# Filler matmuls placed in the TensorE's predicted idle gaps, with the two-bank PSUM tile flattened to one free dimension to make room for them

A Trainium2 kernel in Tile, reviewed for correctness before it was run.

## The reference

~~~python
import math
import jax, jax.numpy as jnp
from jax import lax
import numpy as np
D_MODEL = 1024
BATCH = 1
SEQ = 512
DEPTH = 2
DEC_BATCH = 1
DEC_SEQ = 64
PAST_LEN = 512
CHUNK = 64
C_CONV = D_MODEL // 2
CONV_WIDTH = 31
HEAD_DIM = 64
N_HEADS = (D_MODEL // 2) // HEAD_DIM
N_KV_HEADS = 2
GROUP = N_HEADS // N_KV_HEADS
ATTN_WIDTH = N_HEADS * HEAD_DIM
MIX_WIDTH = C_CONV + ATTN_WIDTH
N_IDX_HEADS = 8
IDX_DIM = 64
TOPK_MAX = 256
ROPE_THETA = 10000.0
QUERY_BLOCK = 128
D_FF = -(-8 * D_MODEL // (3 * 256)) * 256
IN_DIM = 2 * C_CONV + (N_HEADS + 2 * N_KV_HEADS) * HEAD_DIM + N_IDX_HEADS * IDX_DIM + IDX_DIM + N_IDX_HEADS
ALPHA = (2 * DEPTH) ** 0.25
BETA = (8 * DEPTH) ** -0.25
ATTN_SCALE = HEAD_DIM ** -0.5
IDX_SCALE = IDX_DIM ** -0.5
IDX_HEAD_SCALE = N_IDX_HEADS ** -0.5
LN_EPS = 1e-5
kernel_name = "hybrid_conv_dsa_stream_step"
def layer_norm(x, g, b):
    xf = x.astype(jnp.float32)
    mu = jnp.mean(xf, axis=-1, keepdims=True)
    var = jnp.mean(jnp.square(xf - mu), axis=-1, keepdims=True)
    y = (xf - mu) * lax.rsqrt(var + LN_EPS) * g.astype(jnp.float32) + b.astype(jnp.float32)
    return y.astype(x.dtype)
def rope(x, pos):
    half = x.shape[-1] // 2
    inv = ROPE_THETA ** (-jnp.arange(half, dtype=jnp.float32) / half)
    ang = pos.astype(jnp.float32)[:, None] * inv[None, :]
    cos = jnp.cos(ang)[None, :, None, :]
    sin = jnp.sin(ang)[None, :, None, :]
    xf = x.astype(jnp.float32)
    x1, x2 = xf[..., :half], xf[..., half:]
    return jnp.concatenate([x1 * cos - x2 * sin, x2 * cos + x1 * sin], axis=-1).astype(x.dtype)
def conv_mixer(u, conv_state, conv_w, conv_b, ln_g, ln_b):
    full = jnp.concatenate([conv_state.astype(u.dtype), u], axis=1)
    y = lax.conv_general_dilated(full, conv_w[:, None, :].astype(u.dtype), window_strides=(1,),
                                 padding='VALID', dimension_numbers=('NWC', 'WIO', 'NWC'),
                                 feature_group_count=C_CONV) + conv_b
    y = jax.nn.silu(layer_norm(y, ln_g, ln_b))
    return y, full[:, -(CONV_WIDTH - 1):]
def dsa_attention(q, k, v, qi, ki, wi, q_pos, topk):
    B, T = q.shape[0], q.shape[1]
    S = k.shape[1]
    qb = min(QUERY_BLOCK, T)
    nb = T // qb
    key_chunk = jnp.arange(S, dtype=jnp.int32) // CHUNK
    ki32 = ki.astype(jnp.float32)
    bidx = jnp.arange(B)[:, None, None]
    def block(args):
        q_b, qi_b, wi_b, pos_b = args
        q_chunk = pos_b // CHUNK
        admit = key_chunk[None, :] <= q_chunk[:, None]
        dots = jnp.einsum('bqhd,bsd->bqhs', qi_b.astype(jnp.float32), ki32) * IDX_SCALE
        score = jnp.einsum('bqh,bqhs->bqs', wi_b.astype(jnp.float32), jax.nn.relu(dots))
        score = jnp.where(admit[None], score, -jnp.inf)
        _, idx = lax.top_k(score, topk)
        valid = (idx // CHUNK) <= q_chunk[None, :, None]
        kg = k[bidx, idx].astype(jnp.float32)
        vg = v[bidx, idx].astype(jnp.float32)
        qg = q_b.reshape(B, qb, N_KV_HEADS, GROUP, HEAD_DIM).astype(jnp.float32)
        logits = jnp.einsum('bqgrd,bqkgd->bqgrk', qg, kg) * ATTN_SCALE
        logits = jnp.where(valid[:, :, None, None, :], logits, -jnp.inf)
        p = jax.nn.softmax(logits, axis=-1)
        o = jnp.einsum('bqgrk,bqkgd->bqgrd', p, vg)
        return o.reshape(B, qb, ATTN_WIDTH).astype(q.dtype)
    def split(a):
        return jnp.moveaxis(a.reshape((B, nb, qb) + a.shape[2:]), 1, 0)
    out = lax.map(block, (split(q), split(qi), split(wi), q_pos.reshape(nb, qb)))
    return jnp.moveaxis(out, 0, 1).reshape(B, T, ATTN_WIDTH)
def trunk_layer(x, conv_state, k_past, v_past, ki_past,
                w_in, conv_w, conv_b, cln_g, cln_b, w_o, ln1_g, ln1_b,
                w_gate_up, w_down, ln2_g, ln2_b):
    B, T, _ = x.shape
    past = k_past.shape[1]
    pos = jnp.arange(T, dtype=jnp.int32) + past
    sizes = (C_CONV, C_CONV, ATTN_WIDTH, N_KV_HEADS * HEAD_DIM, N_KV_HEADS * HEAD_DIM,
             N_IDX_HEADS * IDX_DIM, IDX_DIM, N_IDX_HEADS)
    points = [sum(sizes[:i + 1]) for i in range(len(sizes) - 1)]
    h = x @ w_in
    a, g, q, k, v, qi, ki, wi = jnp.split(h, points, axis=-1)
    u = a * jax.nn.sigmoid(g)
    conv_out, new_conv = conv_mixer(u, conv_state, conv_w, conv_b, cln_g, cln_b)
    q = rope(q.reshape(B, T, N_HEADS, HEAD_DIM), pos)
    k = rope(k.reshape(B, T, N_KV_HEADS, HEAD_DIM), pos)
    v = v.reshape(B, T, N_KV_HEADS, HEAD_DIM)
    qi = rope(qi.reshape(B, T, N_IDX_HEADS, IDX_DIM), pos)
    ki = rope(ki[:, :, None, :], pos)[:, :, 0]
    wi = wi * IDX_HEAD_SCALE
    k_all = jnp.concatenate([k_past.astype(k.dtype), k], axis=1)
    v_all = jnp.concatenate([v_past.astype(v.dtype), v], axis=1)
    ki_all = jnp.concatenate([ki_past.astype(ki.dtype), ki], axis=1)
    topk = min(TOPK_MAX, k_all.shape[1] // 4)
    attn_out = dsa_attention(q, k_all, v_all, qi, ki_all, wi, pos, topk)
    mix = jnp.concatenate([conv_out, attn_out], axis=-1) @ w_o
    x = layer_norm(ALPHA * x + mix, ln1_g, ln1_b)
    gate, up = jnp.split(x @ w_gate_up, 2, axis=-1)
    ffn = (jax.nn.silu(gate) * up) @ w_down
    x = layer_norm(ALPHA * x + ffn, ln2_g, ln2_b)
    return x, k, v, ki, new_conv
def setup_inputs(seed: int = 0) -> dict:
    key = jax.random.key(seed)
    ks = jax.random.split(key, 20)
    def nrm(k, shape, s):
        return jax.random.normal(k, shape, jnp.float32) * s
    return {
        "x_prompt": nrm(ks[0], (BATCH, SEQ, D_MODEL), 1.0),
        "x_sample": nrm(ks[1], (DEC_BATCH, DEC_SEQ, D_MODEL), 1.0),
        "cache_k": nrm(ks[2], (DEPTH, DEC_BATCH, PAST_LEN, N_KV_HEADS, HEAD_DIM), 1.0),
        "cache_v": nrm(ks[3], (DEPTH, DEC_BATCH, PAST_LEN, N_KV_HEADS, HEAD_DIM), 1.0),
        "cache_k_idx": nrm(ks[4], (DEPTH, DEC_BATCH, PAST_LEN, IDX_DIM), 1.0),
        "state_conv": nrm(ks[5], (DEPTH, DEC_BATCH, CONV_WIDTH - 1, C_CONV), 0.5),
        "w_in": nrm(ks[6], (DEPTH, D_MODEL, IN_DIM), D_MODEL ** -0.5),
        "conv_w": nrm(ks[7], (DEPTH, CONV_WIDTH, C_CONV), CONV_WIDTH ** -0.5),
        "conv_b": nrm(ks[8], (DEPTH, C_CONV), 0.02),
        "conv_ln_g": 1.0 + nrm(ks[9], (DEPTH, C_CONV), 0.02),
        "conv_ln_b": nrm(ks[10], (DEPTH, C_CONV), 0.02),
        "w_o": nrm(ks[11], (DEPTH, MIX_WIDTH, D_MODEL), MIX_WIDTH ** -0.5 * BETA),
        "ln1_g": 1.0 + nrm(ks[12], (DEPTH, D_MODEL), 0.02),
        "ln1_b": nrm(ks[13], (DEPTH, D_MODEL), 0.02),
        "w_gate_up": nrm(ks[14], (DEPTH, D_MODEL, 2 * D_FF), D_MODEL ** -0.5),
        "w_down": nrm(ks[15], (DEPTH, D_FF, D_MODEL), D_FF ** -0.5 * BETA),
        "ln2_g": 1.0 + nrm(ks[16], (DEPTH, D_MODEL), 0.02),
        "ln2_b": nrm(ks[17], (DEPTH, D_MODEL), 0.02),
    }
def reference(x_prompt, x_sample, cache_k, cache_v, cache_k_idx, state_conv,
              w_in, conv_w, conv_b, conv_ln_g, conv_ln_b, w_o, ln1_g, ln1_b,
              w_gate_up, w_down, ln2_g, ln2_b):
    Bp = x_prompt.shape[0]
    dt = x_prompt.dtype
    empty_kv = jnp.zeros((Bp, 0, N_KV_HEADS, HEAD_DIM), dt)
    empty_ki = jnp.zeros((Bp, 0, IDX_DIM), dt)
    zero_conv = jnp.zeros((Bp, CONV_WIDTH - 1, C_CONV), dt)
    hp, hs = x_prompt, x_sample
    kp, vp, kip, cp = [], [], [], []
    ksl, vsl, kisl, csl = [], [], [], []
    for l in range(DEPTH):
        w = (w_in[l], conv_w[l], conv_b[l], conv_ln_g[l], conv_ln_b[l], w_o[l],
             ln1_g[l], ln1_b[l], w_gate_up[l], w_down[l], ln2_g[l], ln2_b[l])
        hp, k1, v1, ki1, c1 = trunk_layer(hp, zero_conv, empty_kv, empty_kv, empty_ki, *w)
        hs, k2, v2, ki2, c2 = trunk_layer(hs, state_conv[l], cache_k[l], cache_v[l], cache_k_idx[l], *w)
        kp.append(k1); vp.append(v1); kip.append(ki1); cp.append(c1)
        ksl.append(k2); vsl.append(v2); kisl.append(ki2); csl.append(c2)
    return (hp, hs,
            jnp.stack(kp), jnp.stack(vp), jnp.stack(kip), jnp.stack(cp),
            jnp.stack(ksl), jnp.stack(vsl), jnp.stack(kisl), jnp.stack(csl))
_drawn_inputs = setup_inputs
def setup_inputs(seed=0):
    import zlib
    import numpy as np
    out = dict(_drawn_inputs(seed))
    spreads = {}
    factors = {'conv_b': 6.432, 'conv_ln_g': 8.0, 'conv_ln_b': 8.0, 'cache_k': 2.758}
    for name, (base, spread) in spreads.items():
        noise = np.random.default_rng([zlib.crc32(name.encode()), seed]).standard_normal(out[name].shape)
        drawn = base * np.exp(spread * noise) if base else spread * noise
        out[name] = __import__('jax').numpy.asarray(drawn.astype(out[name].dtype))
    for name, factor in factors.items():
        out[name] = (out[name] * factor).astype(out[name].dtype)
    return out
~~~

## The kernel before

This version passed the check below.

Parts that the change does not touch are left out, as marked.

~~~python
import heapq
import math
import re
import numpy as np
import concourse.bass as bass
import concourse.tile as tile
from concourse import mybir
from concourse._compat import with_exitstack
F32 = mybir.dt.float32
F32R = mybir.dt.float32r
AF = mybir.ActivationFunctionType
OP = mybir.AluOpType
PSUM = bass.MemoryType.PSUM
P = 128
D = 1024
KD = D // P
NP = 512
NS = 64
T = NP + NS
HT = T // 2
DEPTH = 2
PAST = 512
CC = 512
NCT = CC // P
CW = 31
PAD = CW - 1
HD = 64
NH = 8
IH = 8
DFF = 2816
NF = DFF // P
FH = NF // 2
LN_EPS = 1e-5
ALPHA = (2 * DEPTH) ** 0.25
ATTN_SCALE = HD ** -0.5
IDX_SCALE = HD ** -0.5
IDX_HEAD_SCALE = IH ** -0.5
TOPK_P = 128
TOPK_S = 144
NEG = -1e30
NOT_ADMITTED = -1e38
TAKEN = -3e38
TAKEN_BELOW = -2e38
PH = 8
CB = P // PH
PADS = 32 // PH
CIN = (NP + NS) // PH + 2 * PADS
COUT = CIN - PADS
CJ = 40 // PH
I_S = NP // PH + PADS
UW = PH * CIN
CWID = PH * COUT
O_CB, O_CG, O_CBE = 0, NCT * PH, NCT * PH + NCT
O_G1 = NCT * PH + 2 * NCT
O_B1, O_G2, O_B2 = O_G1 + KD, O_G1 + 2 * KD, O_G1 + 3 * KD
NPRM = O_G1 + 4 * KD
T_QI, T_GA, T_Q, T_K, T_V = 0, 4, 12, 16, 17
KW_M = HD + IH
PARTS = (8, 8, 6)
GA_FIRST = 2
SEL = ((128, 64, 192), (192, 128, 320), (320, 128, 448), (448, 128, 576))
FEED, CONVLN, TOPK, ATT1, TOPK2, ATT, CONV, NEXT = 0, 180000, 200000, 250000, 270000, 300000, 500, 1000000
class View:
    def __init__(self, tile, part, idx, real, runs=None):
        self.tile, self.part, self.idx, self.real, self._runs = tile, part, idx, real, runs
    def _new(self, part, idx, step):
        return View(self.tile, part, idx, lambda: step(self.real()), None if idx is not None else self.runs())
    def runs(self):
        if self._runs is None:
            i = np.unique(self.idx)
            cut = np.flatnonzero(np.diff(i) > 1)
            self._runs = list(zip(i[np.r_[0, cut + 1]].tolist(), (i[np.r_[cut, len(i) - 1]] + 1).tolist()))
        return self._runs
    def columns(self):
        return sum(b - a for a, b in self.runs()) if self.idx is None else self.idx.size
    def __getitem__(self, key):
        key = key if isinstance(key, tuple) else (key,)
        if self.idx is None:
            return self._new(self.part, None, lambda ap: ap[key])
        a, b, _ = key[0].indices(self.part[1] - self.part[0])
        return self._new((self.part[0] + a, self.part[0] + b), self.idx[key[1:]], lambda ap: ap[key])
    def rearrange(self, pattern, **sizes):
        sides = [[t.strip("()").split() for t in re.findall(r"\([^)]*\)|\S+", s)] for s in pattern.split("->")]
        step = lambda ap: ap.rearrange(pattern, **sizes)
        if sides[0][0] != sides[1][0] or len(sides[0][0]) > 1:
            return self._new(self.part, None, step)
        known, flat = dict(sizes), []
        for names, n in zip(sides[0][1:], self.idx.shape):
            rest = math.prod(known[x] for x in names if x in known)
            known.update({x: n // rest for x in names if x not in known})
            flat += names
        x = self.idx.reshape([known[x] for x in flat])
        x = x.transpose([flat.index(n) for names in sides[1][1:] for n in names])
        return self._new(self.part, x.reshape([math.prod(known[n] for n in names) for names in sides[1][1:]]), step)
    def bitcast(self, dt):
        return self._new(self.part, self.idx, lambda ap: ap.bitcast(dt))
    def unsqueeze(self, d):
        return self._new(self.part, np.expand_dims(self.idx, d - 1), lambda ap: ap.unsqueeze(d))
    def to_broadcast(self, shape):
        return self._new(self.part, np.broadcast_to(self.idx, shape[1:]), lambda ap: ap.to_broadcast(shape))
    def meets(self, part, runs):
# ... lines 102 to 108 left out
class Held:
    def __init__(self, pool, shape, dt, tag, name, bufs):
        self.pool, self.shape, self.dt, self.tag, self.name, self.bufs = pool, list(shape), dt, tag, name, bufs
        self.place, self.ap, self.left, self.end, self.seen, self.turn = None, None, 0, 0.0, [], None
class Pool_:
    def __init__(self, pool, bufs, in_turn):
        self.pool, self.bufs, self.in_turn, self.count = pool, bufs, in_turn, {}
    def tile(self, shape, dt, tag=None, name=None, bufs=None):
        t = Held(self.pool, shape, dt, tag or name, name, bufs or self.bufs)
        if self.in_turn or t.tag in IN_TURN:
# ... lines 119 to 121 left out
IN_TURN = ("pt", "a", "p", "r", "w", "tap")
class Op:
    __slots__ = ("engines", "method", "args", "kw", "prio", "cost", "table", "nbytes", "waits", "next", "tiles", "done", "seq", "generate")
class Recorder:
    def __init__(self, plan, *engines):
        self.plan, self.engines = plan, engines
    def __getattr__(self, method):
        return lambda *a, **k: self.plan.record(self.engines, method, a, k)
TABLES = {AF.Exp: "exp", AF.Silu: "silu", AF.Sigmoid: "sigmoid", AF.Sqrt: "sqrt"}
HOP, TABLE_LOAD, TABLE_LEAD = 0.2, 1.283, 0
class Plan:
# ... lines 133 to 138 left out
    def pool(self, ctx, name, bufs=1, in_turn=False, **kw):
        pool = ctx.enter_context(self.tc.tile_pool(name=name, bufs=1, **kw))
# ... lines 141 to 144 left out
        return Pool_(pool, bufs, in_turn)
    def record(self, engines, method, args, kw):
        op = Op()
        op.engines, op.method, op.args, op.kw, op.prio, op.seq = engines, method, args, kw, self.prio, len(self.ops)
        self.prio += 1
        op.next, op.done, op.table, op.nbytes, op.tiles, waits = [], None, None, 0, {}, set()
        views = [(v, i == 0) for i, v in enumerate(args) if isinstance(v, View)]
        views += [(v, n == "accum_out") for n, v in kw.items() if isinstance(v, View)]
        for v, write in views:
            t = v.tile
            op.tiles[id(t)] = t
            for who, part, runs, wrote in t.seen:
                if (write or wrote) and who is not op and v.meets(part, runs):
                    waits.add(who)
        for v, write in views:
            t = v.tile
            if write:
                t.seen = [x for x in t.seen if x[0] is op or not v.covers(x[1], x[2])]
            t.seen.append((op, v.part, v.runs(), write))
        op.waits = waits
        for t in op.tiles.values():
            t.left += 1
        op.cost = {e: self.price(e, op, views) for e in engines}
        self.ops.append(op)
    def price(self, engine, op, views):
        if op.method == "dma_start":
            v = views[0][0]
# ... lines 172 to 200 left out
        return 0.15 + n * (0.0033 if op.method == "tensor_copy" else 0.0021)
    def schedule(self):
        names = ("tensor", "vector", "scalar", "gpsimd", "sync")
        free = dict.fromkeys(names, 0.0)
        soon, ready = {e: [] for e in names}, {e: [] for e in names}
        places, parked, when, turns = {}, {}, {}, {}
        left = {op.seq: len(op.waits) for op in self.ops}
        dma = 0.0
        table, order = None, []
        def offer(op, t, engines=None):
            for e in engines or op.engines:
                heapq.heappush(soon[e], (t, op.prio, op.seq, op))
        def place(t):
            key = (id(t.pool), t.tag)
            ring = places.setdefault(key, [0.0] * t.bufs)
            i = min(range(t.bufs), key=ring.__getitem__)
            return key, i, ring[i] if t.turn in (None, turns.get(key, 0)) else math.inf
        for op in self.ops:
            for w in op.waits:
                w.next.append(op)
            if not op.waits:
                offer(op, 0.0)
        while len(order) < len(self.ops):
# ... lines 224 to 244 left out
            if len(op.engines) > 1:
                o = next(x for x in op.engines if x != e)
                if max(free[o], now) + op.cost[o] < now + op.cost[e]:
                    offer(op, max(free[o], now) + 0.01, (e,))
                    offer(op, now, (o,))
                    continue
            if e == "scalar" and op.table not in (None, table):
                near = [x for x in ready[e] if x[2].done is None and x[2].table in (None, table)
                        and x[0] < op.prio + TABLE_LEAD and all(t.place is not None or place(t)[2] <= now
                                                                for t in x[2].tiles.values())]
                if near:
                    heapq.heappush(ready[e], (op.prio, op.seq, op))
                    op = min(near)[2]
            new = [(t, *place(t)) for t in op.tiles.values() if t.place is None]
            late = max(new, key=lambda x: x[3], default=None)
            if late and late[3] > now:
                if late[3] < math.inf:
                    offer(op, late[3], (e,))
                else:
                    parked.setdefault(late[1], []).append((op, e))
                continue
            for t, key, i, _ in new:
                t.place = i
                places[key][i] = math.inf
                turns[key] = turns.get(key, 0) + 1
            free[e] = now + op.cost[e]
            if e == "scalar" and op.table not in (None, table):
                free[e] += TABLE_LOAD
                table = op.table
            end = free[e]
            if op.method == "dma_start":
                free[e] = now + op.generate
                dma = max(dma, free[e] + 0.65) + op.nbytes / 360e3
                end = dma + 0.7
            op.done = (now, end, e)
            order.append(op)
            for t in op.tiles.values():
                t.left -= 1
                t.end = max(t.end, end)
                if not t.left:
                    key = (id(t.pool), t.tag)
                    places[key][t.place] = t.end + HOP
                    for x, on in parked.pop(key, ()):
                        offer(x, t.end + HOP, (on,))
            for x in op.next:
                hop = 0.0 if x.engines == op.engines == ("tensor",) else 0.06 if x.engines == op.engines else HOP
                when[x.seq] = max(when.get(x.seq, 0.0), end + hop)
                left[x.seq] -= 1
                if not left[x.seq]:
                    offer(x, when[x.seq])
        return order
    def issue(self):
        nc = self.tc.nc
        take = lambda v: v.real() if isinstance(v, View) else v
        with self.tc.manual_schedule():
            for op in self.schedule():
                for t in op.tiles.values():
                    if t.ap is None:
                        tag = f"{t.tag}.{t.place}"
                        t.ap = t.pool.tile(t.shape, t.dt, tag=tag, name=t.name, bufs=1)
                engine = getattr(nc, op.done[2])
                getattr(engine, op.method)(*map(take, op.args), **{k: take(v) for k, v in op.kw.items()})
@with_exitstack
def stream_step(ctx, tc, ins, outs):
    ctx.enter_context(tc.nc.allow_low_precision(reason="float32r parts"))
    nc = Plan(tc)
    const = nc.pool(ctx, "const")
    state = nc.pool(ctx, "state")
    wp = nc.pool(ctx, "wp", 4)
    slot = nc.pool(ctx, "slot", in_turn=True)
    work = nc.pool(ctx, "work", 2)
    small = nc.pool(ctx, "small", 4)
    pb = nc.pool(ctx, "pb", 3, space=PSUM)
    pw = nc.pool(ctx, "pw", space=PSUM)
    dram = nc.pool(ctx, "dram", 2, space=bass.MemoryType.DRAM)
    X = state.tile([P, KD, T], F32, name="X")
    XH = state.tile([P, KD, T], F32R, name="XH")
    XL = state.tile([P, KD, T], F32R, name="XL")
    cos = const.tile([P, T], F32, name="cos")
    sin = const.tile([P, T], F32, name="sin")
    ident = const.tile([P, P], F32, name="ident")
    ones = const.tile([P, P], F32, name="ones")
    bias0 = const.tile([P, P], F32, name="bias0")
    eyes = const.tile([P, CB], F32, name="eyes")
    H = (slice(0, HT), slice(HT, T))
    class at:
        def __init__(self, p):
            self.p = p
        def __enter__(self):
            self.old = nc.prio
            nc.prio = self.p
        def __exit__(self, *a):
            nc.prio = self.old
    def f(x):
        return x.bitcast(F32)
    BANKS = {"b": 3, "a": 2, "p": 1}
    def bank(name, tag="b"):
        return pb.tile([P, 512], F32, tag=tag, name=name, bufs=BANKS[tag])
    def wide(name):
        return pw.tile([P, 2, 512], F32, tag="w", name=name)
    def sl(i, name, shape=(P, T), dt=F32R):
        return slot.tile(list(shape), dt, tag=f"s{i}", name=name)
    def tmp(name, tag, n=T, bufs=2):
        return work.tile([P, n], F32, tag=tag, name=name, bufs=bufs)
    def probs(name):
        return tmp(name, "r", T, 3)
    for h in range(2):
        for k in range(0, KD, 2):
            nc.sync.dma_start(X[:, k:k + 2, H[h]], ins["xT"][:, k:k + 2, H[h]])
    nc.sync.dma_start(cos, ins["cos"])
    nc.sync.dma_start(sin, ins["sin"])
    nc.sync.dma_start(ident, ins["ident"])
    nc.sync.dma_start(eyes, ins["eyes"])
    nc.gpsimd.memset(ones, 1.0)
    nc.gpsimd.memset(bias0, 0.0)
    nc.gpsimd.memset(bias0[0:64, 64:128], NEG)
    for h in range(2):
        for k in range(KD):
            nc.scalar.activation(XH[:, k, H[h]], X[:, k, H[h]], AF.Copy)
            nc.vector.tensor_sub(XL[:, k, H[h]], X[:, k, H[h]], f(XH[:, k, H[h]]))
    def weight(src, n):
        raw = wp.tile([P, KD * P], F32, tag="raw", name="raw", bufs=2)
        hi = wp.tile([P, KD * P], F32R, tag="whi", name="whi")
        lo = wp.tile([P, KD * P], F32R, tag="wlo", name="wlo")
        nc.sync.dma_start(raw[:, :n], src)
        nc.scalar.activation(hi[:, :n], raw[:, :n], AF.Copy)
        nc.either.tensor_sub(lo[:, :n], raw[:, :n], f(hi[:, :n]))
        return hi, lo
    def products(ws, rhs, order="each", ms=None, cols=None, tags="ba", take=None):
        nk = len(rhs)
        ms = ms or [P] * len(ws)
        cols = cols or [H] * len(ws)
        out = [[None, None] for _ in ws]
        def mm3(i, k, h):
            hi, lo = ws[i]
            m, c = ms[i], cols[i][h]
            for j, (a, b) in enumerate(((hi, 0), (hi, 1), (lo, 0))):
                nc.tensor.matmul(out[i][h][:m, :c.stop - c.start], a[:, k * m:(k + 1) * m], rhs[k][b][:, c],
                                 start=(k == 0 and j == 0), stop=(k == nk - 1 and j == 2))
        if order == "each":
            for i in range(len(ws)):
                for h in range(len(cols[i])):
                    out[i][h] = bank("prod", tags[h])
                    for k in range(nk):
                        mm3(i, k, h)
        else:
            for h in range(2):
                for i in range(len(ws)):
                    out[i][h] = bank("prod", ("bbb", "aap")[h][i])
                steps = [(i, k) for i in range(len(ws)) for k in range(nk)]
                if order == "first":
                    steps.sort(key=lambda x: x[1])
                for i, k in steps:
                    mm3(i, k, h)
                if take:
                    for i in range(len(ws)):
                        take(i, h, out[i][h])
        return out
    xs = [(XH[:, k, :], XL[:, k, :]) for k in range(KD)]
    class Moments:
        def __init__(self, s1, s2, count, n, tiles, dst):
            self.s, self.count, self.n, self.tiles, self.dst = (s1, s2), count, n, tiles, dst
            self.m = n // tiles
        def stats(self):
            m, tiles, count = self.m, self.tiles, self.count
            ps = wide("stats")
            for b, c in ((0, 496), (1, 504)):
                for i in range(tiles):
                    nc.tensor.matmul(ps[:m, 0, c + i:c + i + 1], self.s[b][:, i * m:(i + 1) * m], ones[:, 0:1],
                                     start=True, stop=True)
            self.st = st = small.tile([P, 2, 8], F32, tag="st", name="st", bufs=2)
            msq = small.tile([P, 8], F32, tag="msq", name="msq", bufs=2)[:m, :tiles]
            nmu, rstd = st[:m, 0, :tiles], st[:m, 1, :tiles]
            nc.vector.tensor_scalar(nmu, ps[:m, 0, 496:496 + tiles], -1.0 / count, None, op0=OP.mult)
            nc.vector.tensor_mul(msq, nmu, nmu)
            nc.vector.scalar_tensor_tensor(rstd, ps[:m, 0, 504:504 + tiles], 1.0 / count, msq,
                                           op0=OP.mult, op1=OP.subtract)
            nc.vector.tensor_scalar(rstd, rstd, 0.0, LN_EPS, op0=OP.max, op1=OP.add)
            nc.scalar.activation(rstd, rstd, AF.Sqrt)
            nc.vector.reciprocal(rstd, rstd)
        def spread(self, b):
            m, tiles, n, dst = self.m, self.tiles, self.n, self.dst[b]
            per = tiles if tiles == 3 else tiles // 2
            ps = wide("spread")
            for i in range(tiles):
                nc.tensor.matmul(ps[:, i // per, (i % per) * m:(i % per + 1) * m],
                                 self.st[:m, b, i:i + 1].to_broadcast([m, P]), ident[:m, :m], start=True, stop=True)
            if tiles > per:
                nc.scalar.activation(dst.rearrange("p (a b) -> p a b", a=2), ps[:, :, :n // 2], AF.Copy)
            else:
                nc.scalar.activation(dst, ps[:, 0, :n], AF.Copy)
    class Sums:
        def __init__(self):
            self.s1 = slot.tile([P, UW], F32, tag="u0", name="s1")[:, :T]
            self.s2 = slot.tile([P, UW], F32, tag="u1", name="s2")[:, :T]
        def add(self, m, h, last=False):
            x = X[:, m, H[h]]
            a, b = self.s1[:, H[h]], self.s2[:, H[h]]
            if m == 0:
                ps = bank("shift")
                nc.tensor.matmul(ps[:, :HT], ones, x, start=True, stop=True)
                nc.vector.scalar_tensor_tensor(x, ps[:, :HT], -1.0 / P, x, op0=OP.mult, op1=OP.add)
                if h == 0:
                    self.c = slot.tile([P, UW], F32, tag="u2", name="shift")[:, :T]
                nc.scalar.activation(self.c[:, H[h]], ps[:, :HT], AF.Copy, scale=-1.0 / P)
                nc.gpsimd.tensor_copy(a, x)
                nc.scalar.activation(b, x, AF.Square)
                return
            eng = nc.vector if last else nc.gpsimd
            sq = probs("sq")[:, :HT]
            nc.scalar.activation(sq, x, AF.Square)
            eng.tensor_add(a, a, x)
            eng.tensor_add(b, b, sq)
        def norm(self, prm, og, ob, h, last):
            x = lambda k: X[:, k, H[h]]
            nmu, rstd = dst = [tmp(x, x, HT) for x in ("nmu", "rstd")]
            mo = Moments(self.s1[:, H[h]], self.s2[:, H[h]], D, HT, 3, dst)
            mo.stats()
            mo.spread(0)
            mo.spread(1)
            for k in range(KD):
                nc.vector.tensor_add(x(k), x(k), nmu)
                nc.vector.tensor_mul(x(k), x(k), rstd)
                nc.scalar.activation(x(k), x(k), AF.Identity, scale=prm[:, og + k:og + k + 1],
                                     bias=prm[:, ob + k:ob + k + 1])
                if last:
                    nc.sync.dma_start(outs["y"][:, k, H[h]], x(k))
                else:
                    nc.scalar.activation(XH[:, k, H[h]], x(k), AF.Copy)
                    nc.either.tensor_sub(XL[:, k, H[h]], x(k), f(XH[:, k, H[h]]))
    def residual(prm, wsrc, nk, rhs, og, ob, alpha, last=False):
        s = Sums()
        def take(m, h, ps):
            x = X[:, m, H[h]]
            if m == 0:
# ... lines 480 to 490 left out
        warm = small.tile([P, 1], F32, tag="warm", name="warm", bufs=2)
# ... lines 492 to 498 left out
        products(ws, rhs, "last", take=finish)
    def rope(ps, rows=P, cols=H):
        a = cols[0].start
        h = tmp("rope_h", "rope_h")[:, :T - a]
# ... lines 503 to 512 left out
        nc.vector.tensor_mul(h, h, cos[:, a:])
        nc.gpsimd.tensor_mul(hs, hs, sin[:, a:])
        nc.vector.tensor_add(h, h, hs)
        return h
    def parts(x, hi, lo, eng=None):
        nc.scalar.activation(hi, x, AF.Copy)
        (eng or nc.vector).tensor_sub(lo, x, f(hi))
        return hi, lo
    LO, UP = slice(0, 64), slice(64, 128)
    def stacks(x, a, b, pieces=((0, 0, T),)):
        for d, i, n in pieces:
            d, i = slice(d, d + n), slice(i, i + n)
            nc.scalar.activation(a[LO, d], x[LO, i], AF.Copy)
            nc.vector.tensor_sub(a[UP, d], x[LO, i], f(a[LO, d]))
            nc.scalar.activation(b[UP, d], x[UP, i], AF.Copy)
            nc.vector.tensor_sub(b[LO, d], x[UP, i], f(b[UP, d]))
    def both(x, dsts):
        for g, src in enumerate((LO, UP)):
            hi, lo = dsts[g]
            nc.scalar.activation(hi[LO], x[src], AF.Copy)
            nc.scalar.activation(hi[UP], x[src], AF.Copy)
            nc.gpsimd.tensor_sub(lo[LO], x[src], f(hi[src]))
            nc.gpsimd.tensor_sub(lo[UP], x[src], f(hi[src]))
    def layer(l):
        base = l * NEXT + tc_base
        nc.prio = base + FEED
        w_in = ins["w_in"]
        def wl(t):
            return weight(w_in[l, t], KD * P)
        cs, sums_ = [None] * 4, []
        def convolve(c):
            wv = slot.tile([P, PH, CJ * PH], F32, tag="wv", name="wv")
            nc.sync.dma_start(wv, ins["cw"][l, c])
            v = slot.tile([P, PH, CIN], F32, tag=f"c{c}", name=f"v{c}")
            ud = dram.tile([P, PH, CIN], F32, tag="ud", name="ud")
            nc.sync.dma_start(ud, us[c])
            for q in range(PH):
                nc.sync.dma_start(v[q * CB:(q + 1) * CB], ud[:, q, :].rearrange("(b c) t -> c b t", c=CB))
            ps = wide("conv")
            for b in range(PH):
                sw = tmp("taps", "tap", CJ * P)
                shape = [P, CJ * PH, CB]
                nc.gpsimd.tensor_mul(sw.rearrange("p (a b) -> p a b", b=CB), eyes.unsqueeze(1).to_broadcast(shape),
                                     wv[:, b, :].unsqueeze(2).to_broadcast(shape))
                o = b % 4 * COUT
                for j in range(CJ):
                    nc.tensor.matmul(ps[:, b // 4, o:o + COUT], sw[:, j * P:(j + 1) * P], v[:, b, j:j + COUT],
                                     start=(j == 0), stop=(j == CJ - 1))
            y = slot.tile([P, PH, COUT], F32, tag=f"u{c}", name=f"y{c}")
            for h in range(2):
                nc.vector.tensor_add(y[:, 4 * h:4 * h + 4, :], ps[:, h, :4 * COUT].rearrange("p (b t) -> p b t", b=4),
                                     prm[0][:, O_CB + c * PH + 4 * h:O_CB + c * PH + 4 * h + 4].unsqueeze(2)
                                     .to_broadcast([P, 4, COUT]))
            convolved(c, y)
        def convolved(c, y):
            byph = slot.tile([P, PH, COUT], F32, tag=f"c{c}", name=f"c{c}")
            yd = dram.tile([P, PH, COUT], F32, tag="yd", name="yd")
            nc.sync.dma_start(yd, y)
            for b in range(PH):
                nc.sync.dma_start(byph[b * CB:(b + 1) * CB], yd[:, b, :].rearrange("(p c) t -> c p t", c=CB))
            cs[c] = byph.rearrange("p a b -> p (a b)")
        def conv_sums():
            def square(x):
                sq = tmp("csq", "tap", UW)[:, :CWID]
                nc.scalar.activation(sq, x, AF.Square)
                return sq
            for c in range(4):
                acc = cs[c]
                if c == 0:
                    shift = slot.tile([P, UW], F32, tag="u0", name="cshift")[:, :CWID]
                    ps = wide("cshift")
                    for h in range(2):
                        nc.tensor.matmul(ps[:, h, :CWID // 2], ones, acc[:, h * CWID // 2:(h + 1) * CWID // 2],
                                         start=True, stop=True)
                    nc.scalar.activation(shift.rearrange("p (a b) -> p a b", a=2), ps[:, :, :CWID // 2], AF.Copy,
                                         scale=-1.0 / P)
                eng = nc.vector if c == 3 else nc.gpsimd
                eng.tensor_add(acc, acc, shift)
                if c == 1:
                    s1 = slot.tile([P, UW], F32, tag="u1", name="cs1")[:, :CWID]
                    eng.tensor_add(s1, cs[0], acc)
                elif c > 1:
                    eng.tensor_add(s1, s1, acc)
                if c == 2:
                    s2 = slot.tile([P, UW], F32, tag="u2", name="cs2")[:, :CWID]
                    eng.tensor_add(s2, square(cs[0]), square(cs[1]))
                if c > 1:
                    eng.tensor_add(s2, s2, square(acc))
            return s1, s2
        us = []
        def glu(c, pg, pa):
            u = slot.tile([P, PH, CIN], F32, tag=f"u{c}", name=f"u{c}")
            nc.gpsimd.memset(u[:, :, 0:PADS], 0.0)
            nc.sync.dma_start(u[:, :, I_S:I_S + PADS], ins["st"][l, c])
            sg = tmp("sg", "sg")
            for h in range(2):
                nc.scalar.activation(sg[:, H[h]], pg[h][:, :HT], AF.Sigmoid)
            for i, h, a, n in ((PADS, 0, 0, HT), (PADS + HT // PH, 1, HT, NP - HT), (I_S + PADS, 1, NP, NS)):
                step = lambda x: x.rearrange("p (t s) -> p t s", s=PH)
                nc.vector.tensor_mul(u[:, :, i:i + n // PH].rearrange("p s t -> p t s"),
                                     step(pa[h][:, a - h * HT:a - h * HT + n]), step(sg[:, a:a + n]))
            nc.sync.dma_start(outs["conv_p"][l, c], u[:, :, I_S - PADS:I_S])
            nc.sync.dma_start(outs["conv_s"][l, c], u[:, :, CIN - PADS:])
            us.append(u)
            with at(base + CONV + 1000 * c):
                convolve(c)
# ... lines 619 to 622 left out
        def params():
            prm.append(slot.tile([P, NPRM], F32, tag="prm", name="prm"))
            nc.sync.dma_start(prm[0], ins["prm"][:, l, :])
        if GA_FIRST:
            p0, p1, p2 = products([wl(T_GA), wl(T_GA + 1), wl(T_GA + 2)], xs, "first")
            params()
            glu(0, p0, p1)
# ... lines 630 to 634 left out
        two, one = (slice(P, HT), slice(HT, T)), (slice(P, T),)
        def queries(ps, j, cols=H):
            pieces = ((0, 0, T),) if cols is H else ((0, 0, NP - P), (NP - NS, NP - P, NS))
            stacks(rope(ps, cols=cols), qs[2 * j], qs[2 * j + 1], pieces)
# ... lines 639 to 661 left out
        wtok = small.tile([P, 32], F32, tag="wtok", name="wtok", bufs=1)
# ... lines 663 to 665 left out
        def score(i):
            a, n, s = SEL[i]
            whole = slot.tile([P, max(s, 2 * P)], F32, tag=f"sel{i}", name=f"sel{i}")
# ... lines 669 to 702 left out
        def take_best(tiles):
            for r in range(TOPK_S // 8):
                for i in tiles:
# ... lines 706 to 711 left out
                    m8 = small.tile([P, 8], F32, tag=f"m8{i}", name="m8", bufs=1)
# ... lines 713 to 721 left out
        b3 = slot.tile([P, 4 * P], F32, tag="bias3", name="bias3")
# ... lines 723 to 743 left out
        for h in range(2):
            nc.scalar.activation(vf[:, H[h]], ps[h][:, :HT], AF.Copy)
        nc.sync.dma_start(outs["v"][l], vf)
        vt = slot.tile([P, 5, P], F32, tag="vt", name="vt")
        pv, pn = bank("vtr"), bank("vtr")
        for t in range(4):
            nc.tensor.transpose(pv[:, t * P:(t + 1) * P], vf[:, t * P:(t + 1) * P], ident)
        nc.tensor.transpose(pn[:NS, :P], vf[:, NP:], ident)
        nc.scalar.activation(vt[:, 0:4, :].rearrange("p a b -> p (a b)"), pv, AF.Copy)
        nc.scalar.activation(vt[0:NS, 4, :], pn[:NS, :P], AF.Copy)
        qs = [sl(h, f"q{h}") for h in range(NH)]
        for j in range(4):
            queries(products([wl(T_Q + j)], xs, tags="bb")[0], j)
        qsm = slot.tile([P, NH * NS], F32R, tag="qsm", name="qsm")
        for h in range(NH):
            nc.gpsimd.tensor_copy(qsm[:, h * NS:(h + 1) * NS], f(qs[h][:, NP:]))
        vp = slot.tile([P, 4, P], F32, tag="vp", name="vp")
        nc.sync.dma_start(vp, ins["vp"][l])
        kp = []
        for g in range(2):
            raw = tmp("kpt", "pt", CC)
            nc.sync.dma_start(raw, ins["kpt"][l, g])
            kp.append(parts(raw, sl(12 + 2 * g, f"kph{g}", (P, PAST)), sl(13 + 2 * g, f"kpl{g}", (P, PAST)), nc.gpsimd))
        feed2 = nc.prio
        bias = [bias0, None, None, None, None]
        state_ = {}
        def logits(t, u):
            s = (t + 1) * P if t < 4 else PAST + NS
            if u == 0:
                state_[t] = (small.tile([P, NH], F32, tag="sums", name="sums", bufs=2),
                             small.tile([P, NH], F32, tag="mx", name="mx", bufs=2),
                             tmp("o", "sg"))
            sums, mx, _ = state_[t]
            if t < 4:
                g = u // 4
                ps = bank("qk", "a")
                for p in range(2):
                    nc.tensor.matmul(ps[:, :s], qs[u][:, t * P:(t + 1) * P], ks[g][p][:, :s],
                                     start=(p == 0), stop=(p == 1))
            else:
                g = u // 2
                ps = wide("qk").rearrange("p a b -> p (a b)")
                q = qsm[:, u * P:(u + 1) * P]
                for p in range(2):
                    nc.tensor.matmul(ps[:, :PAST], q, kp[g][p], start=(p == 0), stop=(p == 1))
                    nc.tensor.matmul(ps[:, PAST:s], q, ks[g][p][:, NP:], start=(p == 0), stop=(p == 1))
            pr = probs("prob")
            nc.vector.tensor_tensor_reduce(pr[:, :s], ps[:, :s], bias[t][:, :s], -ATTN_SCALE, 3e38,
                                           op0=OP.add, op1=OP.min, accum_out=mx[:, u:u + 1])
            nc.scalar.activation(pr[:, :s], pr[:, :s], AF.Exp, bias=mx[:, u:u + 1], scale=-1.0, accum_out=sums[:, u:u + 1])
            return pr
        def values(t, u, pr):
            s = (t + 1) * P if t < 4 else PAST + NS
            sums, _, o = state_[t]
            pt = tmp("pt", "pt", CC)
            pp = bank("pp", "p")
            nb = min(t + 1, 4)
            for b in range(nb):
                nc.tensor.transpose(pp[:, b * P:(b + 1) * P], pr[:, b * P:(b + 1) * P], ident)
            nc.scalar.activation(pt[:, :nb * P], pp[:, :nb * P], AF.Copy)
            if t == 4:
                pn = bank("pp", "p")
                nc.tensor.transpose(pn[:NS, :P], pr[:, PAST:s], ident)
                ptn = tmp("ptn", "nmu", HT)[:, :P]
                nc.scalar.activation(ptn[:NS], pn[:NS, :P], AF.Copy)
            d = HD if t < 4 else P
            if u % 4 == 0:
                state_["po"] = bank("po")
            pv = state_["po"][:, (u % 4) * d:(u % 4 + 1) * d]
            gd = slice(u // 4 * HD, (u // 4 + 1) * HD) if t < 4 else slice(0, P)
            for b in range(nb):
                nc.tensor.matmul(pv, pt[:, b * P:(b + 1) * P], (vt if t < 4 else vp)[:, b, gd],
                                 start=(b == 0), stop=(b == t))
            if t == 4:
                nc.tensor.matmul(pv, ptn[:NS], vt[:NS, 4, :], start=False, stop=True)
            if u % 4 != 3:
                return
            po = state_["po"]
            rs = small.tile([P, 4], F32, tag="rs", name="rs", bufs=2)
            nc.vector.reciprocal(rs, sums[:, u - 3:u + 1])
            if t < 4:
                g = u // 4
                nc.vector.tensor_mul(
                    o[:, g * 256:(g + 1) * 256].rearrange("p (b e d) -> p e b d", b=2, e=2),
                    po[:, :4 * HD].rearrange("p (e b d) -> p e b d", e=2, d=HD),
                    rs.rearrange("p (e b) -> p e b", e=2).unsqueeze(3).to_broadcast([P, 2, 2, HD]))
                if g == 0:
                    return
# ... lines 832 to 927 left out
_OUTS = {
# ... lines 929 to 931 left out
def _layout(x_prompt, x_sample, cache_k, cache_v, cache_k_idx, state_conv, w_in, conv_w, conv_b, conv_ln_g,
# ... lines 933 to 935 left out
    a["xT"] = x.T.reshape(KD, P, T).transpose(1, 0, 2)
    def tiles(w, cols):
        w = w[:, :, cols]
        return w.reshape(DEPTH, -1, P, len(cols) // P, P).transpose(0, 3, 2, 1, 4).reshape(DEPTH, len(cols) // P, P, -1)
# ... lines 940 to 961 left out
    a["prm"] = np.concatenate([
        np.tile(conv_b.reshape(DEPTH, NCT * PH, CB), (1, 1, PH)).transpose(2, 0, 1),
# ... lines 964 to 981 left out
    a["eyes"] = np.tile(np.eye(CB, dtype=np.float32), (PH, 1))
# ... lines 983 to 990 left out
def build(shapes):
    import concourse.bacc as bacc
    nc = bacc.Bacc("TRN2", target_bir_lowering=False, num_devices=1)
    ins = {k: nc.dram_tensor(f"in_{k}", s, F32, kind="ExternalInput").ap() for k, s in shapes.items()}
    outs = {k: nc.dram_tensor(f"out_{k}", s, F32, kind="ExternalOutput").ap() for k, s in _OUTS.items()}
# ... lines 996 to 1014 left out
~~~

## The change

The change keeps the PE array's clock from dropping while the TensorE waits for data. A second timing pass, `filled`, replays the planned order with more detailed per-engine costs. Wherever the TensorE would idle for more than 0.4 µs, and before its first instruction, it inserts small matmuls of `ones` by `ones`. Their output goes to 128 columns of the two-bank "w" tile that no real computation uses, and on real "w" tiles without `start`, so they leave other accumulation groups alone. The "w" tile becomes `[P, 1024]`, and the `spread` and `cshift` reads that spanned both banks are split into one read per bank.

~~~diff
--- before.py
+++ after.py
@@ -49,8 +49,9 @@
 CJ = 40 // PH
 I_S = NP // PH + PADS
 UW = PH * CIN
 CWID = PH * COUT
+WB = CWID // 2
 O_CB, O_CG, O_CBE = 0, NCT * PH, NCT * PH + NCT
 O_G1 = NCT * PH + 2 * NCT
 O_B1, O_G2, O_B2 = O_G1 + KD, O_G1 + 2 * KD, O_G1 + 3 * KD
 NPRM = O_G1 + 4 * KD
@@ -292,17 +293,75 @@
                 left[x.seq] -= 1
                 if not left[x.seq]:
                     offer(x, when[x.seq])
         return order
+    def filled(self, order):
+        free, ended, place_end, out = dict.fromkeys(("tensor", "vector", "scalar", "gpsimd", "sync"), 0.0), {}, {}, []
+        late = {"tensor": 0.2, "vector": 0.09, "scalar": 0.1, "gpsimd": 0.2, "sync": 0.0}
+        dma, table, begun = 0.0, None, False
+        one = self.spacing(self.ops[-1], P, True)
+        for op in order:
+            e = op.done[2]
+            t = free[e]
+            for w in op.waits:
+                if w.done[2] != e:
+                    t = max(t, ended[w.seq] + 0.1)
+                elif e != "tensor":
+                    t = max(t, ended[w.seq] + 0.02)
+            for x in op.tiles.values():
+                last = place_end.get((id(x.pool), x.tag, x.place))
+                if last and last[0] is not x:
+                    t = max(t, last[1] + 0.1)
+            if op.method == "dma_start":
+                free[e] = t + op.generate
+                dma = max(dma, free[e] + 0.65) + op.nbytes / 300e3
+                end = dma + 1.2
+            else:
+                cost = op.cost[e]
+                if e == "tensor":
+                    views = [v for v in op.args if isinstance(v, View)]
+                    cost = self.spacing(op, views[0].columns(), F32R not in (views[1].tile.dt, views[2].tile.dt))
+                    n = int((t - free[e]) / (one + 0.08)) if t - free[e] > 0.4 else 0
+                    if not begun:
+                        n, begun = int((t - 1.0) / one), True
+                    out += [None] * n
+                if e == "scalar" and op.table not in (None, table):
+                    t += TABLE_LOAD
+                    table = op.table
+                free[e] = t + cost
+                end = t + cost + late[e]
+            out.append(op)
+            ended[op.seq] = end
+            for x in op.tiles.values():
+                key = (id(x.pool), x.tag, x.place)
+                last = place_end.get(key)
+                place_end[key] = x, max(end, last[1]) if last and last[0] is x else end
+        return out
+    def spacing(self, op, n, full):
+        if op.method == "transpose":
+            return 0.111
+        if n == 1:
+            return 0.16
+        return 2 * max(0.111, 0.0065 + 0.000875 * n) if full else max(0.111, 0.0065 + 0.0004375 * n)
     def issue(self):
         nc = self.tc.nc
         take = lambda v: v.real() if isinstance(v, View) else v
         with self.tc.manual_schedule():
-            for op in self.schedule():
+            idle = None
+            for op in self.filled(self.schedule()):
+                if op is None:
+                    out, cols, ones = self.filler
+                    if idle is None:
+                        t = out
+                        first = idle = t.pool.tile(t.shape, t.dt, tag=f"{t.tag}.0", name=t.name, bufs=1)
+                    nc.tensor.matmul(idle[:, cols], take(ones), take(ones), start=idle is first, stop=True, skip_group_check=True)
+                    continue
                 for t in op.tiles.values():
                     if t.ap is None:
                         tag = f"{t.tag}.{t.place}"
                         t.ap = t.pool.tile(t.shape, t.dt, tag=tag, name=t.name, bufs=1)
+                        if t.tag == self.filler[0].tag:
+                            idle = t.ap
                 engine = getattr(nc, op.done[2])
                 getattr(engine, op.method)(*map(take, op.args), **{k: take(v) for k, v in op.kw.items()})
 @with_exitstack
 def stream_step(ctx, tc, ins, outs):
@@ -340,9 +399,9 @@
     BANKS = {"b": 3, "a": 2, "p": 1}
     def bank(name, tag="b"):
         return pb.tile([P, 512], F32, tag=tag, name=name, bufs=BANKS[tag])
     def wide(name):
-        return pw.tile([P, 2, 512], F32, tag="w", name=name)
+        return pw.tile([P, 1024], F32, tag="w", name=name)
     def sl(i, name, shape=(P, T), dt=F32R):
         return slot.tile(list(shape), dt, tag=f"s{i}", name=name)
     def tmp(name, tag, n=T, bufs=2):
         return work.tile([P, n], F32, tag=tag, name=name, bufs=bufs)
@@ -355,8 +414,9 @@
     nc.sync.dma_start(sin, ins["sin"])
     nc.sync.dma_start(ident, ins["ident"])
     nc.sync.dma_start(eyes, ins["eyes"])
     nc.gpsimd.memset(ones, 1.0)
+    nc.filler = Held(pw.pool, [P, 1024], F32, "w", "idle", 1), slice(512 + WB, 512 + WB + P), ones
     nc.gpsimd.memset(bias0, 0.0)
     nc.gpsimd.memset(bias0[0:64, 64:128], NEG)
     for h in range(2):
         for k in range(KD):
@@ -409,16 +469,16 @@
             m, tiles, count = self.m, self.tiles, self.count
             ps = wide("stats")
             for b, c in ((0, 496), (1, 504)):
                 for i in range(tiles):
-                    nc.tensor.matmul(ps[:m, 0, c + i:c + i + 1], self.s[b][:, i * m:(i + 1) * m], ones[:, 0:1],
+                    nc.tensor.matmul(ps[:m, c + i:c + i + 1], self.s[b][:, i * m:(i + 1) * m], ones[:, 0:1],
                                      start=True, stop=True)
             self.st = st = small.tile([P, 2, 8], F32, tag="st", name="st", bufs=2)
             msq = small.tile([P, 8], F32, tag="msq", name="msq", bufs=2)[:m, :tiles]
             nmu, rstd = st[:m, 0, :tiles], st[:m, 1, :tiles]
-            nc.vector.tensor_scalar(nmu, ps[:m, 0, 496:496 + tiles], -1.0 / count, None, op0=OP.mult)
+            nc.vector.tensor_scalar(nmu, ps[:m, 496:496 + tiles], -1.0 / count, None, op0=OP.mult)
             nc.vector.tensor_mul(msq, nmu, nmu)
-            nc.vector.scalar_tensor_tensor(rstd, ps[:m, 0, 504:504 + tiles], 1.0 / count, msq,
+            nc.vector.scalar_tensor_tensor(rstd, ps[:m, 504:504 + tiles], 1.0 / count, msq,
                                            op0=OP.mult, op1=OP.subtract)
             nc.vector.tensor_scalar(rstd, rstd, 0.0, LN_EPS, op0=OP.max, op1=OP.add)
             nc.scalar.activation(rstd, rstd, AF.Sqrt)
             nc.vector.reciprocal(rstd, rstd)
@@ -426,14 +486,12 @@
             m, tiles, n, dst = self.m, self.tiles, self.n, self.dst[b]
             per = tiles if tiles == 3 else tiles // 2
             ps = wide("spread")
             for i in range(tiles):
-                nc.tensor.matmul(ps[:, i // per, (i % per) * m:(i % per + 1) * m],
-                                 self.st[:m, b, i:i + 1].to_broadcast([m, P]), ident[:m, :m], start=True, stop=True)
-            if tiles > per:
-                nc.scalar.activation(dst.rearrange("p (a b) -> p a b", a=2), ps[:, :, :n // 2], AF.Copy)
-            else:
-                nc.scalar.activation(dst, ps[:, 0, :n], AF.Copy)
+                o = 512 * (i // per) + i % per * m
+                nc.tensor.matmul(ps[:, o:o + m], self.st[:m, b, i:i + 1].to_broadcast([m, P]), ident[:m, :m], start=True, stop=True)
+            for a in range(0, n, per * m):
+                nc.scalar.activation(dst[:, a:a + per * m], ps[:, a // (per * m) * 512:][:, :per * m], AF.Copy)
     class Sums:
         def __init__(self):
             self.s1 = slot.tile([P, UW], F32, tag="u0", name="s1")[:, :T]
             self.s2 = slot.tile([P, UW], F32, tag="u1", name="s2")[:, :T]
@@ -553,15 +611,15 @@
                 sw = tmp("taps", "tap", CJ * P)
                 shape = [P, CJ * PH, CB]
                 nc.gpsimd.tensor_mul(sw.rearrange("p (a b) -> p a b", b=CB), eyes.unsqueeze(1).to_broadcast(shape),
                                      wv[:, b, :].unsqueeze(2).to_broadcast(shape))
-                o = b % 4 * COUT
+                o = b // 4 * 512 + b % 4 * COUT
                 for j in range(CJ):
-                    nc.tensor.matmul(ps[:, b // 4, o:o + COUT], sw[:, j * P:(j + 1) * P], v[:, b, j:j + COUT],
+                    nc.tensor.matmul(ps[:, o:o + COUT], sw[:, j * P:(j + 1) * P], v[:, b, j:j + COUT],
                                      start=(j == 0), stop=(j == CJ - 1))
             y = slot.tile([P, PH, COUT], F32, tag=f"u{c}", name=f"y{c}")
             for h in range(2):
-                nc.vector.tensor_add(y[:, 4 * h:4 * h + 4, :], ps[:, h, :4 * COUT].rearrange("p (b t) -> p b t", b=4),
+                nc.vector.tensor_add(y[:, 4 * h:4 * h + 4, :], ps[:, 512 * h:512 * h + 4 * COUT].rearrange("p (b t) -> p b t", b=4),
                                      prm[0][:, O_CB + c * PH + 4 * h:O_CB + c * PH + 4 * h + 4].unsqueeze(2)
                                      .to_broadcast([P, 4, COUT]))
             convolved(c, y)
         def convolved(c, y):
@@ -581,12 +639,13 @@
                 if c == 0:
                     shift = slot.tile([P, UW], F32, tag="u0", name="cshift")[:, :CWID]
                     ps = wide("cshift")
                     for h in range(2):
-                        nc.tensor.matmul(ps[:, h, :CWID // 2], ones, acc[:, h * CWID // 2:(h + 1) * CWID // 2],
+                        nc.tensor.matmul(ps[:, 512 * h:512 * h + WB], ones, acc[:, h * CWID // 2:(h + 1) * CWID // 2],
                                          start=True, stop=True)
-                    nc.scalar.activation(shift.rearrange("p (a b) -> p a b", a=2), ps[:, :, :CWID // 2], AF.Copy,
-                                         scale=-1.0 / P)
+                    for h in range(2):
+                        nc.scalar.activation(shift[:, h * WB:(h + 1) * WB], ps[:, 512 * h:512 * h + WB], AF.Copy,
+                                             scale=-1.0 / P)
                 eng = nc.vector if c == 3 else nc.gpsimd
                 eng.tensor_add(acc, acc, shift)
                 if c == 1:
                     s1 = slot.tile([P, UW], F32, tag="u1", name="cs1")[:, :CWID]
@@ -781,9 +840,9 @@
                     nc.tensor.matmul(ps[:, :s], qs[u][:, t * P:(t + 1) * P], ks[g][p][:, :s],
                                      start=(p == 0), stop=(p == 1))
             else:
                 g = u // 2
-                ps = wide("qk").rearrange("p a b -> p (a b)")
+                ps = wide("qk")
                 q = qsm[:, u * P:(u + 1) * P]
                 for p in range(2):
                     nc.tensor.matmul(ps[:, :PAST], q, kp[g][p], start=(p == 0), stop=(p == 1))
                     nc.tensor.matmul(ps[:, PAST:s], q, ks[g][p][:, NP:], start=(p == 0), stop=(p == 1))
~~~

## The check

The check is the build for the chip, then a run in the instruction-level simulator with its race detector on. The run must end, and the outputs must be finite and agree with the reference within bounds. The ways it can end:

A. it passes
B. a data race: two accesses to the same memory (SBUF, PSUM or DRAM) that nothing orders, a PSUM bank conflict among them
C. a semaphore race: a wait that different increments can meet, or an increment or clear that is not ordered with a wait and can change what the wait sees
D. deadlock or hang: instructions wait on each other for ever, whether the build finds the cycle, the simulator stops, or the run times out
E. NaN or inf turns up in an output or on the way
F. wrong values: finite, but they differ from the reference by more than the check allows
G. a read of memory that was never written or still holds another tile's data, or an access out of bounds
H. the build refuses the kernel: no space, an operand or instruction that the hardware rules do not allow, or a check of the builder such as low-precision accumulation
I. the chip stops the program with an error

## The review, before the run

**Filler columns against real columns of the "w" tile.** `CIN` = 80, `COUT` = 76, `CWID` = 608, `WB` = 304. The filler slice is 816..943, which is columns 304..431 of the second bank.
- Convolution: `o = b // 4 * 512 + b % 4 * COUT` reaches at most 512 + 228 + 76 = 816, exclusive.
- `spread`: 0..287 for three tiles. For the 608-column convolution norm the halves are 0..303 and 512..815.
- `stats`: 496..511, in the first bank.
- `cshift`: 0..303 and 512..815.
- `qk`: up to `s` = 576.

No shown use meets the filler. Every filler stays inside one bank.

**Written-bits.** A filler with `start=True` clears the whole second bank, but `start=idle is first` allows that only on the private "idle" tile, before any real "w" tile exists. Later fillers carry no `start`, so an open group in that bank keeps its bits. A real `start=True` clears the filler's bits, and the next filler then overwrites columns nobody reads. The first tile's fillers write finite 128s over the initial NaN. Later sums grow by 128 per filler and stay finite.

**`first` and `idle` defined.** The first TensorE instruction needs `X` and a weight tile, so its predicted `t` is around ten microseconds or more. With `one` = 2 × 0.1185 = 0.237 µs, `n = int((t - 1.0) / one)` is several dozen. A filler therefore precedes any real "w" tile, and `first` is bound. `ones` comes from a gpsimd memset that is ready at time 0, so its tile exists when `take(ones)` runs.

**Slot reuse.** The idle tile and the real ones share the tag `w.0` with `bufs=1`. `idle = t.ap` switches at the operation that first writes the new tile, and no filler touches an older tile afterwards. The plan places the next "w" tile only after the last use of the previous one. The issued list is thus a valid sequential order, and fillers add no cycle.

**PSUM bank conflict.** A filler may follow or precede the vector `tensor_add` that reads `ps[:, 512 * h:512 * h + 4 * COUT]` in the same bank, at disjoint columns. The plan does not know about this pair. Both accesses are to the same Tile tile, though, and Tile orders same-bank accesses within a tensor even when columns differ. The wait costs time but leaves no race. Across tiles, the new tile's first matmul waits for every accessor of the old one, and fillers follow it on the same engine.

**Group check.** Fillers pass `skip_group_check=True`. Convolution taps 1..4 have the same producers as tap 0, so none of them opens a gap of its own inside a group. A `qk` group could be split by a late low part, but a filler without `start` does not hurt it.

**Flattening.** Every shown `wide` user was converted. `ps[:, a // (per * m) * 512:][:, :per * m]` gives 0 and 512 for 304-column halves, and one pass for 288. The two-part `cshift` and `spread` copies cover the same elements as before. The tile is still 4 KiB, so the pool keeps 3 + 2 + 1 + 2 = 8 banks.

**`filled` itself.** All waits appear earlier in `order`, so `ended[w.seq]` exists. The shown TensorE calls pass three views positionally, so `views[2]` is valid. `spacing` on the last recorded operation only needs its method name.

**Least trusted place.** Consider a filler without `start` on a "w" tile whose second bank has not been started, such as a `stats` tile or a convolution before `b` = 4. By the Trainium skill's PSUM page, a set bit survives and the matmul adds to what is there, which an earlier tile wrote. The bytes are finite and never read out. A simulator that counted the accumulation as a read by the new tile would refuse it. The matmul names these bytes only as its output, which makes a refusal less likely. A second, smaller doubt is an unconverted use of `wide` in code not shown.

Chances: A 71%, B 5%, C 1%, D 2%, E 3%, F 3%, G 9%, H 5%, I 1%.

Forecast: A

## The result

The version read memory that it had not written, or went out of bounds.

~~~text
RuntimeError: Attempt to read data for psum tensor spread_3553 (id: 188) accessed memory that's potentially conflicting with
  - qk_3020 (line 361, id: 163)
~~~

## The repair

A later version passed the same check. Against the failing version:

~~~diff
--- before.py
+++ after.py
@@ -340,27 +340,30 @@
         if op.method == "transpose":
             return 0.111
         if n == 1:
             return 0.16
         return 2 * max(0.111, 0.0065 + 0.000875 * n) if full else max(0.111, 0.0065 + 0.0004375 * n)
     def issue(self):
         nc = self.tc.nc
         take = lambda v: v.real() if isinstance(v, View) else v
         with self.tc.manual_schedule():
-            idle = None
+            t, cols, ones = self.filler
+            idle, due, group = t.pool.tile(t.shape, t.dt, tag=f"{t.tag}.0", name=t.name, bufs=1), 0, False
             for op in self.filled(self.schedule()):
                 if op is None:
-                    out, cols, ones = self.filler
-                    if idle is None:
-                        t = out
-                        first = idle = t.pool.tile(t.shape, t.dt, tag=f"{t.tag}.0", name=t.name, bufs=1)
-                    nc.tensor.matmul(idle[:, cols], take(ones), take(ones), start=idle is first, stop=True, skip_group_check=True)
+                    due += 1
+                while due and not group:
+                    nc.tensor.matmul(idle[:, cols], take(ones), take(ones), start=True, stop=True)
+                    due -= 1
+                if op is None:
                     continue
+                if op.method == "matmul" and op.args[0].tile.tag == self.filler[0].tag:
+                    group = not op.kw["stop"]
                 for t in op.tiles.values():
                     if t.ap is None:
                         tag = f"{t.tag}.{t.place}"
                         t.ap = t.pool.tile(t.shape, t.dt, tag=tag, name=t.name, bufs=1)
                         if t.tag == self.filler[0].tag:
                             idle = t.ap
                 engine = getattr(nc, op.done[2])
                 getattr(engine, op.method)(*map(take, op.args), **{k: take(v) for k, v in op.kw.items()})
 @with_exitstack
~~~

## Why

The fault is in the filler line `nc.tensor.matmul(idle[:, cols], take(ones), take(ones), start=idle is first, stop=True, skip_group_check=True)`, together with `idle = t.ap`.

`cols` is 512 + 304 = 816 up to 944, in the second bank of the "w" tile. In the shown code only fillers write there. `start=idle is first` holds on the private "idle" tile alone. As soon as a real "w" tile is allocated, `idle` names that tile and every later filler has `start` false. Such a matmul adds to PSUM wherever the written-bit is set, so it reads its own output columns.

The order of events that fits the message:

1. A `qk` tile holds slot `w.0`. Its matmul into `ps[:, PAST:s]` with `start=(p == 0)` clears the second bank's bits. A filler issued under this tile after that would write 816..943 and set their bits again.
2. The slot passes on. A `stats` tile writes only columns 496..511. A `spread` with three tiles writes only 0..287. Neither touches the second bank, so its bits and bytes stay as the `qk` tile left them.
3. A filler is issued with `idle` naming the `spread` tile. It accumulates, which reads 816..943 as data of `spread_3553`. Those bytes still belong to `qk_3020`, and the simulator refuses.

Counted from the hunk headers, line 361 is `t.ap = t.pool.tile(t.shape, t.dt, tag=tag, name=t.name, bufs=1)`. The tool's line therefore marks where the `qk` tile was made and not the reading instruction. The evacuating copies in `spread` do not explain the message. For 288 columns they read 0..287, and for 608 columns in eight parts 0..303 and 512..815, which is exactly what the matmuls wrote. The repair leaves them unchanged and passes.

In the repair the line that removes the fault is `nc.tensor.matmul(idle[:, cols], take(ones), take(ones), start=True, stop=True)`. Every filler now overwrites and reads nothing old. This is a cure and does not merely silence the check.

A filler with `start=True` clears the bits of the whole second bank, and an open group there would lose its partial sum. For this reason `due` and `group` hold fillers back while a "w" matmul has `stop` false. They guard the new `start`; they do not cure the old read. Allocating `idle` before the loop only replaces the `None` and `first` handling. Dropping `skip_group_check` rests on each filler being a closed group of its own and on `due` and `group` holding fillers back from open groups.

One weakness remains, read from the code and not run. `group` remembers only the last "w" matmul. In `qk` two groups interleave: the third matmul closes the first bank's group and sets `group` to false while the second bank's group still awaits its fourth. On a chip, a filler issued there would make the fourth overwrite the sum. The repaired version passed, so in that schedule no harm from this showed.

The evidence does not settle which filler was refused, or whether that `spread` had three parts or eight with its fifth not yet issued.

## On a chip

The refused read itself would do no visible harm on a chip: by the Trainium skill's PSUM page, a matmul without the first-in-group flag adds where the bit is set and overwrites where it is clear, and no shown code reads columns 816..943. As far as the shown code goes, only the checker objects. This rests on that page and on the column arithmetic; nothing was run on a chip.

## The review in hindsight

The review found the place and named it as least trusted: "a filler without `start` on a "w" tile whose second bank has not been started, such as a `stats` tile". It even wrote that the matmul "adds to what is there, which an earlier tile wrote". It then gave G 9% and chose A.

The step that went wrong is "The matmul names these bytes only as its output, which makes a refusal less likely." It leaned on an output operand not being counted as a read. An accumulating matmul reads its output wherever the bit is set, and the simulator follows those bits and refuses bytes of an earlier tile. The sentence before it had already named the refusal that follows if the accumulation counts as a read, so the doubt was set aside and not closed.

The code would have shown it before any run. `idle = t.ap` moves the fillers to each new tile, `start=idle is first` is false there for good, and a three-part `spread` ends at column 287. Nothing in such a tile writes 816..943 before its first filler. What the printed code left open was whether a gap fell there and whether the bits were set when it did. Under "Written-bits", leaving `start` off was weighed for the open groups it spares and the values it leaves, but not for whose bytes it adds to, and the final word there was that the sums "stay finite".

## What to carry to other kernels

Treat a matmul without `start` as a read of its output columns. For every tile it can land on, look for an earlier write to those same columns in that same tile; if there is none, the bytes are those of an earlier tile of the slot, not necessarily the one just before, or were never written. When scratch work borrows unused columns of a tile whose slot is reused, repeat this check for each tile that takes the slot. Changing such a matmul to `start=True` removes the read but clears the written-bits of the whole bank on the quadrants it writes, so keep it out of any group open there.
